# A change to a kernel

A Trainium2 kernel in Tile for eight cores. Each change is traced through the code before it is run; then its result is given, and at the end why.

## The inputs

From the reference program:

~~~python
D_MODEL = 1024
BATCH = 1
SEQ = 512
DEPTH = 2
CONV_CH = D_MODEL // 2
CONV_WIDTH = 31
DIFF_HEADS = 4
DIFF_HEAD_DIM = (D_MODEL // 2) // DIFF_HEADS // 2
DIFF_QK = 2 * DIFF_HEADS * DIFF_HEAD_DIM
DIFF_V = DIFF_HEADS * 2 * DIFF_HEAD_DIM
ROPE_THETA = 500000.0
ROT_DIM = DIFF_HEAD_DIM // 4
GDN_HEADS = 4
GDN_HEAD_DIM = (D_MODEL // 2) // GDN_HEADS
GDN_W = GDN_HEADS * GDN_HEAD_DIM
GDN_CONV = 4
GDN_CHUNK = 64
FOX_HEADS = 4
FOX_HEAD_DIM = (D_MODEL // 2) // FOX_HEADS
FOX_W = FOX_HEADS * FOX_HEAD_DIM
Q_BLOCK = 128
D_FF = ((8 * D_MODEL + 3 * 256 - 1) // (3 * 256)) * 256
EVEN_IN = 2 * CONV_CH + 2 * DIFF_QK + DIFF_V
ODD_IN = 4 * GDN_W + 2 * GDN_HEADS + 3 * FOX_W + FOX_HEADS
MIX_W = CONV_CH + DIFF_V
kernel_name = 'hybrid_conformer_diffattn_gdn_fox'
~~~

The reference program's inputs, by name, type and shape, before any split over the cores:

~~~text
x: bfloat16 [1, 512, 1024]
mix_norm_w: bfloat16 [2, 1024]
ffn_norm_w: bfloat16 [2, 1024]
final_norm_w: bfloat16 [1024]
w_in_even: bfloat16 [1, 1024, 2560]
conv_w: bfloat16 [1, 31, 512]
conv_b: bfloat16 [1, 512]
conv_ln_w: bfloat16 [1, 512]
conv_ln_b: bfloat16 [1, 512]
lambda_q1: bfloat16 [1, 64]
lambda_k1: bfloat16 [1, 64]
lambda_q2: bfloat16 [1, 64]
lambda_k2: bfloat16 [1, 64]
diff_subln_w: bfloat16 [1, 128]
gdn_conv_w: bfloat16 [1, 4, 1536]
w_in_odd: bfloat16 [1, 1024, 3596]
gdn_a_log: bfloat16 [1, 4]
gdn_dt_bias: bfloat16 [1, 4]
gdn_norm_w: bfloat16 [1, 128]
fox_forget_bias: bfloat16 [1, 4]
w_out: bfloat16 [2, 1024, 1024]
w_gate: bfloat16 [2, 1024, 2816]
w_up: bfloat16 [2, 1024, 2816]
w_down: bfloat16 [2, 2816, 1024]
~~~

## The kernel

This version passes the check below. Parts that the changes do not touch are left out, as marked.

~~~python
import numpy as np
import ml_dtypes
from concourse import mybir, bass
AF = mybir.ActivationFunctionType
OP = mybir.AluOpType
BF = mybir.dt.bfloat16
F32 = mybir.dt.float32
X = mybir.AxisListType.X
G8 = [list(range(8))]
ALL = ("core_a", "core_b", "hbm")
def input_shard_spec():
    return {
# ... lines 13 to 16 left out
def _consts():
    p = np.arange(128)
    f = {}
    b = {}
    b["ident"] = np.eye(128)
    b["onesD"] = np.full((128, 128), 1 / 1024)
    b["dup"] = (p[:, None] % 64 == p[None, :] % 64) * 1.0
    b["ones512"] = np.full((128, 128), 1 / 512)
    b["ones128"] = np.full((128, 128), 1 / 128)
    b["cmask"] = np.where(p[None, :] <= p[:, None], 0.0, -1e9)
    perm = np.zeros((128, 128))
# ... lines 28 to 34 left out
    b["ones1"] = np.ones((128, 128))
    lo = p[:, None] > p[None, :]
    m8 = (lo & (p[:, None] // 8 == p[None, :] // 8)) * 1.0
    b["m8t"] = -m8.T
    for l in (8, 16, 32, 64):
        m = ((p[:, None] // (2 * l) == p[None, :] // (2 * l)) & (p[:, None] % (2 * l) >= l) & (p[None, :] % (2 * l) < l)) * 1.0
        b["mt%d" % l] = -m.T
# ... lines 42 to 48 stand in the diff
    C = np.ones((128, 512))
    S = np.zeros((128, 512))
    for half in (0, 64):
        for d in range(8):
            C[half + d] = C[half + 8 + d] = np.cos(ang[:, d])
            S[half + d] = np.sin(ang[:, d])
            S[half + 8 + d] = -np.sin(ang[:, d])
    C[:64] *= 0.125
    S[:64] *= 0.125
    b["ropec"], b["ropes"] = C, S
    return b, f
def kernel(tc, ins, outs):
    nc = tc.nc
    V, A, P, T, SY = nc.vector, nc.scalar, nc.gpsimd, nc.tensor, nc.sync
    out = outs[0]
    pid = SY.partition_id()
    h4 = pid % 4
    hi = pid // 4
    def cat(d, dtype, name):
# ... lines 68 to 71 left out
        arr = np.ascontiguousarray(np.concatenate(list(d.values()), 1).astype(dtype))
        return offs, arr, o
    bd, fd = _consts()
    boff, barr, bn = cat(bd, ml_dtypes.bfloat16, "cb")
    foff, farr, fn = cat(fd, np.float32, "cf")
# ... lines 77 to 82 stand in the diff
        class _Top:
            def tile(self, *a, **k):
                return pools[-1].tile(*a, **k)
        sp = _Top()
# ... lines 87 to 94 left out
        def ps(shape=(128, 512), dt=F32):
            return pp.tile(list(shape), dt, tag="p", name="p")
        with tc.manual_schedule(engines={mybir.EngineType.Activation, mybir.EngineType.Pool}):
            A.preload_act_table_set("natural_log_exp_and_others")
            dm = wp.tile([128, 512], BF, name="dm")
            V.memset(dm[:], 0.0)
            pdm = ps()
            for _ in range(7):
                T.matmul(pdm[:], dm[:, 0:128], dm[:], start=True, stop=True)
            cbt = [wp.tile([128, b_ - a_], BF, name="cb%d" % i) for i, (a_, b_) in enumerate(zip(cuts, cuts[1:]))]
# ... lines 105 to 107 left out
            stg0 = sp0.tile([8, 128], BF, name="stg0")
            for t in range(4):
                SY.dma_start(out=xt[t][:], in_=ins["x"][0, 128 * t : 128 * t + 128, :])
                if t == 0:
                    SY.dma_start(out=stg0[:], in_=ins["mix_norm_w"][0].rearrange("(r p) -> r p", p=128))
                    SY.dma_start(out=cbt[0][:], in_=cbd[0][:, :])
            stgc = sp0.tile([17, 128], BF, name="stgc")
            V.memset(stgc[:], 0.0)
            stg = sp0.tile([41, 128], BF, name="stg")
            stl = sp0.tile([21, 128], BF, name="stl")
            wev = wp.tile([128, 8, 512], BF, tag="win", name="wev")
            wi = ins["w_in_even"][0].rearrange("(c p) n -> p c n", p=128)
            def ld(dst, base, n):
                SY.dma_start(out=dst, in_=wi[:, :, bass.ds(base, n)])
            ld(wev[:, :, 0:64], pid * 64 + 1024, 64)
            for s in range(2):
                n = 16 - s
                SY.dma_start(out=stgc[0:n, 64 * s : 64 * s + 64], in_=ins["conv_w"][0, s : s + 2 * n - 1 : 2, bass.ds(pid * 64, 64)])
                SY.dma_start(out=stgc[16:17, 64 * s : 64 * s + 64], in_=ins["conv_b"][:, bass.ds(pid * 64, 64)])
            ld(wev[:, :, 64:128], pid * 64 + 1536, 64)
            ld(wev[:, :, 128:192], pid * 64 + 512, 64)
            ld(wev[:, :, 192:256], pid * 64, 64)
            SY.dma_start(out=cbt[2][:], in_=cbd[2][:, :])
            ld(wev[:, :, 256:384], (pid // 2) * 128 + 2048, 128)
            SY.dma_start(out=cbt[1][:], in_=cbd[1][:, :])
# ... lines 133 to 139 stand in the diff
            def vec(name, ap, n):
                nonlocal row
                SY.dma_start(out=stg[row : row + n, :], in_=ap)
                cols[name] = row
                row += n
            r8 = lambda a: a.rearrange("(r p) -> r p", p=128)
            for i, k in enumerate(["lambda_q1", "lambda_k1", "lambda_q2", "lambda_k2"]):
                SY.dma_start(out=lamv[:, i, :], in_=ins[k][0].partition_broadcast(128))
            SY.dma_start(out=facr[:], in_=fac_d[bass.ds(pid, 1), :][0].partition_broadcast(128))
            def early_vecs():
                SY.dma_start(out=stg[0:16, :], in_=ins["mix_norm_w"][:, :].rearrange("l (r p) -> (l r) p", p=128))
                SY.dma_start(out=stg[16:32, :], in_=ins["ffn_norm_w"][:, :].rearrange("l (r p) -> (l r) p", p=128))
                cols.update(mix0=0, mix1=8, ffn0=16, ffn1=24)
                vec("clnw", r8(ins["conv_ln_w"][0]), 4)
# ... lines 154 to 162 stand in the diff
                    SY.dma_start(out=stl[9 + 4 * t : 13 + 4 * t, :], in_=ins["gdn_conv_w"][0, :, bass.ds(h4 * 128 + 512 * t, 128)])
                cols.update(fin=41, gnorm=49, sc0=50, sc1=54, sc2=58)
            def cB(k):
                o, n = boff[k]
                i = max(j for j in range(4) if cuts[j] <= o)
                return cbt[i][:, o - cuts[i] : o - cuts[i] + n]
            def cF(k):
                o, n = foff[k]
                return cf[:, o : o + n]
            ident = cB("ident")
            wout = [None, None]
# ... lines 174 to 180 stand in the diff
                d = SY.dma_start(out=dst, in_=src)
                for prev in wq[-2:-1]:
                    tc.add_manual_dep(d.ins, prev.ins.name, DEP, reason="weight stream depth")
                if gate and gate[0] is not None:
                    tc.add_manual_dep(d.ins, gate[0].ins.name, DEP, reason="weight stream gate")
                wq.append(d)
            gate = []
            def load_out(l, mid=None):
                wout[l] = wp.tile([128, 8, 1024], BF, tag="wout", name="wout%d" % l)
                src = ins["w_out"][l].rearrange("(c p) n -> p c n", p=128)
                for j in range(4):
                    if j == 2 and mid:
                        mid()
                    wload(wout[l][:, 2 * j : 2 * j + 2, :], src[:, 2 * j : 2 * j + 2, :])
            def load_ffn(l):
                for j in range(2):
                    c = slice(4 * j, 4 * j + 4)
                    wload(wg[l][:, c, :], ins["w_gate"][l].rearrange("(c p) n -> p c n", p=128)[:, c, :])
                    wload(wu[l][:, c, :], ins["w_up"][l].rearrange("(c p) n -> p c n", p=128)[:, c, :])
                wload(wd[l][:, 0:2, :], ins["w_down"][l, 0:256, :].rearrange("(c p) n -> p c n", p=128))
                wload(wd[l][0:96, 2, :], ins["w_down"][l, 256:352, :])
            def mid0():
                early_vecs()
                SY.dma_start(out=xs[:], in_=ins["x"][0, bass.ds(pid * 64, 64), :])
            load_out(0, mid0)
            load_ffn(0)
            vc = wp.tile([128, 62], F32, name="vc")
# ... lines 208 to 210 left out
            def colb(k, n, w):
                c = cols[k]
                return vc[:, c : c + n].unsqueeze(2).to_broadcast([128, n, w])
            vc0 = wp.tile([128, 8], F32, name="vc0")
# ... lines 215 to 217 left out
            vcc = wp.tile([128, 17], F32, name="vcc")
            Hx = [sp0.tile([128, 4, 512], BF, tag="H%d" % j, bufs=2, name="Hx%d" % j) for j in range(2)]
# ... lines 220 to 227 left out
            def diag(t):
                c = slice(t, t + 1)
                V.tensor_scalar(dgs[t][:, 0], ident, rst[:, c], None, op0=OP.mult)
                P.tensor_copy(rhi[:, c], rst[:, c])
                P.tensor_tensor(rlo[:, c], rst[:, c], rhi[:, c], op=OP.subtract)
                P.tensor_scalar(dgs[t][:, 1], ident, rlo[:, c], None, op0=OP.mult)
            def rstd(t):
                c = slice(t, t + 1)
                A.activation(rst[:, c], sst[:, c], AF.Ln, bias=1e-6, scale=1.0 / 1024)
                A.activation(rst[:, c], rst[:, c], AF.Exp, scale=-0.5)
# ... lines 238 to 247 left out
            def xcp(t, j):
                p = pxs[t, j]
                dst = Hx[j][:, :, 128 * t : 128 * t + 128]
                if t >= 2 and j == 1:
                    for c in range(4 if t < 3 else 2):
                        A.mul(dst[:, c, :], p[:, c, :], vc0[:, 4 * j + c : 4 * j + c + 1])
                    if t == 3:
                        V.tensor_tensor(dst[:, 2:4], p[:, 2:4], vc0[:, 6:8].unsqueeze(2).to_broadcast([128, 2, 128]), op=OP.mult)
                else:
                    V.tensor_tensor(dst, p[:], vc0[:, 4 * j : 4 * j + 4].unsqueeze(2).to_broadcast([128, 4, 128]), op=OP.mult)
# ... lines 258 to 298 left out
            def nm(s):
                cnt[0] += 1
                return "%s_%d" % (s, cnt[0])
            def LE():
                A.preload_act_table_set("natural_log_exp_and_others")
            def SILU():
                A.preload_act_table_set("silu_and_others")
            def rsqrt_to(dst, src, scale, eps, post=0.0):
                A.activation(dst, src, AF.Ln, bias=eps, scale=scale)
                A.activation(dst, dst, AF.Exp, bias=post, scale=-0.5)
            warm_last = [None]
            def warm(n, src):
# ... lines 311 to 316 stand in the diff
                for j in range(2):
                    c0 = cols[wname] + 4 * j
                    hT = sp.tile([128, 4, 64], BF, tag="hT%d" % j, bufs=2, name=nm("hT"))
                    V.tensor_tensor(hT[:], xT[:, 4 * j : 4 * j + 4], vc[:, c0 : c0 + 4].unsqueeze(2).to_broadcast([128, 4, 64]), op=OP.mult)
                    hs.append(hT)
                pss = ps((128, 64))
                for j in range(2):
                    h = slice(4 * j, 4 * j + 4)
                    A.activation(sq[:, h], xT[:, h], AF.Square)
                    for c in range(4 * j, 4 * j + 4):
                        T.matmul(pss[:], cB("onesD"), sq[:, c, :], start=c == 0, stop=c == 7)
# ... lines 328 to 351 stand in the diff
                if H is None:
                    return Hx[c // 4][:, c % 4, :]
                return H[c // 4][:, :, c % 4, :]
            def natural(pv, name):
                vT = sp.tile([128, 512], BF, name=name + "T")
                V.tensor_tensor(vT[:], pv[:], R, op=OP.mult)
# ... lines 358 to 363 left out
            def softmax_tile(src, width, fac_ap, pfx):
                nmx = sp.tile([128, 1], F32, tag=pfx + "nm", bufs=4, name="nm")
                V.reduce_max(nmx[:], src, axis=X, negate=True)
                pe = sp.tile([128, 512], BF, tag=pfx + "pe", bufs=3, name="pe")
                sm = sp.tile([128, 1], F32, tag=pfx + "sm", bufs=4, name="sm")
                A.activation(pe[:, 0:width], src, AF.Exp, bias=nmx[:], accum_out=sm[:])
                rc = sp.tile([128, 1], F32, tag=pfx + "rc", bufs=4, name="rc")
                V.reciprocal(rc[:], sm[:])
                if fac_ap is not None:
                    V.tensor_tensor(rc[:], rc[:], fac_ap, op=OP.mult)
                pn = sp.tile([128, 512], BF, tag=pfx + "pn", bufs=4, name="pn")
                V.tensor_scalar(pn[:, 0:width], pe[:, 0:width], rc[:], None, op0=OP.mult)
                return pn
            def pv_tile(t, pn, vs, po, dst, pfx):
                w = 128 * (t + 1)
                ppt = ps((128, 512), BF)
                for kb in range(t + 1):
                    T.transpose(ppt[:, kb * 128 : kb * 128 + 128], pn[:, kb * 128 : kb * 128 + 128], ident)
                pt = sp.tile([128, 512], BF, tag=pfx + "pt", bufs=2, name="pt")
                V.tensor_copy(pt[:, 0:w], ppt[:, 0:w])
# ... lines 384 to 389 stand in the diff
                late_vecs()
                SY.dma_start(out=cbt[3][:], in_=cbd[3][:, :])
                SY.dma_start(out=cf[:], in_=cf_d[:, :])
            def load_wod():
                wod = wp.tile([128, 8, 512], BF, tag="win", name="wod")
                wio = ins["w_in_odd"][0].rearrange("(c p) n -> p c n", p=128)
# ... lines 396 to 403 stand in the diff
            yT = sp.tile([128, 8, 64], BF, name="yT0")
            def proj(H, w, lo, n=128):
                p = ps((n, 512))
                for c in range(8):
                    last[0] = T.matmul(p[:], w[:, c, lo : lo + n], hk(H, c), start=c == 0, stop=c == 7)
                return p
            def out_mm(l, p, yT, kc, j):
                for f_ in range(4):
                    fc = 4 * j + f_
                    T.matmul(p[j][:, f_, :], wout[l][:, kc, fc * 128 : fc * 128 + 128], yT[:, kc, :],
                             start=(kc == 0 and f_ == 0), stop=(kc == 7), skip_group_check=True)
            def out_proj_a(l, yT):
                p = [ps((128, 4, 64)) for _ in range(2)]
# ... lines 417 to 420 left out
            def out_proj_b(l, p, yT, xT):
                xn = sp.tile([128, 8, 64], F32, tag="xn", bufs=2, name=nm("xn"))
                for j in range(2):
                    for kc in range(4, 8):
                        out_mm(l, p, yT, kc, j)
                    V.tensor_tensor(xn[:, 4 * j : 4 * j + 4], p[j][:], xT[:, 4 * j : 4 * j + 4], op=OP.add)
                return xn
            H = None
            with scratch("m0"):
                H = None
# ... lines 431 to 435 left out
                V.tensor_tensor(t1[:], pqk[:], cB("ropec"), op=OP.mult)
                V.tensor_tensor(t2[:], pqk[:], cB("ropes"), op=OP.mult)
                for i in range(16):
                    (V if i >= 11 else P).tensor_scalar(cdg[:, i, :], cB("dup"), vcc[:, i : i + 1], 0.5, op0=OP.mult, op1=OP.mult)
                pgv = proj(H, wev, 128)
                sg = sp.tile([128, 512], F32, name="sg")
                A.activation(sg[64:128], pgv[0:64], AF.Tanh, scale=0.5)
                pr = ps()
                T.matmul(pr[:], ident, t1[:], start=True, stop=False)
                T.matmul(pr[:], cB("perm"), t2[:], start=False, stop=True)
                qk = [sp.tile([64, 512], BF, name="rope%d" % n_) for n_ in range(2)]
                A.copy(qk[0][:], pr[0:64])
                A.copy(qk[1][:], pr[64:128])
# ... lines 449 to 452 left out
                V.scalar_tensor_tensor(U[0:64, 30:542], sg[64:128], 1.0, pgv[64:128], op0=OP.add, op1=OP.mult)
                V.scalar_tensor_tensor(U[64:128, 29:541], sg[64:128], 1.0, pgv[64:128], op0=OP.add, op1=OP.mult)
                LE()
                pv = proj(H, wev, 256)
                vT = sp.tile([128, 512], BF, name="vT")
                A.copy(vT[:], pv[:])
# ... lines 459 to 462 left out
                V.reduce_sum(ls[:], lp[:], axis=X)
                le = sp.tile([128, 2], F32, name="le")
                A.activation(le[:], ls[:], AF.Exp)
                lam = sp.tile([128, 1], F32, name="lam")
                V.tensor_tensor(lam[:], le[:, 0:1], le[:, 1:2], op=OP.subtract)
                fac = sp.tile([128, 1], F32, name="fac")
                V.tensor_scalar(fac[:], lam[:], 0.2, facr[:, 1:2], op0=OP.add, op1=OP.mult)
                V.tensor_tensor(fac[:], fac[:], facr[:, 0:1], op=OP.add)
                mm_.__exit__(None, None, None)
                pSs = []
                for t in range(4):
# ... lines 474 to 476 left out
                    T.matmul(pS[:, w - 128 : w], ident, cB("cmask"), start=False, stop=True)
# ... lines 478 to 499 left out
                A.activation(cs[:], pc[:].rearrange("p (s f) -> p s f", s=8), AF.Identity, bias=vcc[:, 16:17])
# ... lines 501 to 505 left out
                subw = wp.tile([128, 1], F32, name="subw")
# ... lines 507 to 509 left out
                ds_ = sp.tile([128, 8, 64], BF, name="ds")
# ... lines 511 to 514 left out
                A.copy(ds_[:, 0:4], po[:, 0:4])
# ... lines 516 to 521 left out
                V.tensor_copy(xT[:], pst[:])
                with tc.manual_schedule(engines={mybir.EngineType.PE, mybir.EngineType.DVE}):
                    pm = ps((128, 64))
                    for r in range(8):
                        T.matmul(pm[:], cB("onesD"), cr[:, r, :], start=r == 0, stop=r == 7)
                    xc = sp.tile([128, 4, 64], F32, name="xc")
                    for s in range(2):
                        q_ = slice(64 * s, 64 * s + 64)
                        V.tensor_tensor(xc[q_], cr[q_, s::2, :], pm[q_].unsqueeze(1).to_broadcast([64, 4, 64]), op=OP.subtract)
# ... lines 531 to 534 left out
                    for r in range(4):
                        T.matmul(pvr[:], cB("ones512"), sqc[:, r, :], start=r == 0, stop=r == 3)
                    warm(9, sqc[:].rearrange("p c f -> p (c f)"))
                    rsc = sp.tile([128, 64], F32, name="rsc")
                    rsqrt_to(rsc[:], pvr[:], 1.0, 1e-5)
                    SILU()
                    V.tensor_tensor(xc[:], xc[:], rsc[:].unsqueeze(1).to_broadcast([128, 4, 64]), op=OP.mult)
                    V.tensor_tensor(xc[:], xc[:], colb("clnb", 4, 64), op=OP.add)
                    A.activation(yT[:, 0:4, :], xc[:], AF.Silu)
                    LE()
                    yd = sp.tile([128, 4, 64], F32, name="yd")
                    V.tensor_tensor(yd[:], dr[:, 0::2, :], dr[:, 1::2, :], op=OP.add)
# ... lines 547 to 549 left out
                    T.matmul(pd[:], cB("ones128"), sqd[:], start=True, stop=True)
                    pyo = out_proj_a(0, yT)
                    rsd = sp.tile([128, 4, 64], F32, name="rsd")
                    rsqrt_to(rsd[:], pd[:], 1.0, 1e-6)
                    V.scalar_tensor_tensor(yT[:, 4:8, :], yd[:], subw[:], rsd[:], op0=OP.mult, op1=OP.mult)
                    warm(2, sqd[:].rearrange("p c f -> p (c f)"))
            def build_sdg():
                pst = ps((128, 21), BF)
                T.transpose(pst[:], stl[:], ident[0:21, 0:21])
                V.tensor_copy(vc[:, 41:62], pst[:])
# ... lines 560 to 567 stand in the diff
                pu = [ps((fw[i], 512)) for i in range(3)]
                for half in range(2):
                    for i in range(3):
                        for dst, w in ((pg[i], wg[l]), (pu[i], wu[l])):
                            for c in range(4 * half, 4 * half + 4):
                                if (half, i, c) == (0, 0, 1) and w is wg[l]:
                                    gate[:] = [last[0]]
                                last[0] = T.matmul(dst[:], w[:, c, i * 128 : i * 128 + fw[i]], hk(H, c), start=c == 0, stop=c == 7)
# ... lines 576 to 579 left out
                for i in range(3):
                    g = sp.tile([128, 512], F32, tag="gs", bufs=2, name="g")
                    V.tensor_tensor(g[0 : fw[i]], pg[i][:], R[0 : fw[i]], op=OP.mult)
                    A.activation(g[0 : fw[i]], g[0 : fw[i]], AF.Silu)
                    a = sp.tile([128, 512], BF, tag="act%d" % i, bufs=2, name="a")
                    V.tensor_tensor(a[0 : fw[i]], pu[i][:], g[0 : fw[i]], op=OP.mult)
                    act.append(a)
                LE()
                xn = sp.tile([128, 8, 64], F32, tag="xn", bufs=2, name=nm("xn"))
                rrs = [sp.tile([128, 8, 4, 64], BF, tag="rr%d" % j, bufs=1, name=nm("rr")) for j in range(2)]
                with tc.collective(replica_groups=G8, shared_outs=[r[:] for r in rrs], sems=2) as cc:
# ... lines 591 to 605 stand in the diff
                        inc = cc.remote_dma_broadcast_einops(rrs[j][:], sd[:], remote_sem=cc.sems[j], rearrange="R p S c f -> S p R c f")
                        cc.wait_inc(cc.sems[j], inc, acquire=[rrs[j][:]])
                for j in range(2):
                    p = ps((128, 4, 64))
# ... lines 610 to 612 left out
                        warm(14, rrs[0][:, 0].rearrange("p c f -> p (c f)"))
                    xr = sp.tile([128, 4, 64], F32, tag="xr", bufs=2, name=nm("xr"))
                    V.tensor_tensor(xr[:], p[:], rs[:].unsqueeze(1).to_broadcast([128, 4, 64]), op=OP.mult)
                    V.tensor_tensor(xn[:, 4 * j : 4 * j + 4, :], xr[:], xT[:, 4 * j : 4 * j + 4, :], op=OP.add)
# ... lines 617 to 651 stand in the diff
                V.tensor_copy(hi_[:], x)
                V.tensor_tensor(lo_[:], x, hi_[:], op=OP.subtract)
                return hi_, lo_
# ... lines 655 to 662 stand in the diff
                    P.memset(r[:, 0:3], 0.0)
                    raw.append(r)
                def conv(j):
                    p = ps()
                    for i in range(4):
                        T.matmul(p[:], sdg[:, 4 * j + i, :], raw[j][:, i : i + 512], start=i == 0, stop=i == 3)
                    return p
                HC = (slice(0, 256), slice(256, 512))
                HV = (slice(0, 2), slice(2, 4))
# ... lines 672 to 712 stand in the diff
                for k_, l_ in enumerate((tri, cB("ones1"))):
                    for i, x_ in enumerate(ghl):
                        T.matmul(pgc[:, k_, :], l_, x_[:], start=i == 0, stop=i == 1, skip_group_check=True)
                pG = ps((128, 4, 128))
                for t in range(4):
                    for i, x_ in enumerate(ghl):
                        T.matmul(pG[:, t, :], x_[:, t : t + 1].to_broadcast([128, 128]), tri, start=i == 0, stop=i == 1)
                vmm(0, 3)
                pnk = ps()
                for h in HC:
                    T.matmul(pnk[:, h], cB("ones1"), sqk[:, h], start=True, stop=True)
                vmm(3, 8)
                pcq = conv(0)
                gcl = sp.tile([128, 2, 4], F32, name="gcl")
# ... lines 727 to 733 stand in the diff
                for t in range(4):
                    V.scalar_tensor_tensor(Gm[:, t, :], pG[:, t, :], gc[:, t : t + 1], cF("dmask"), op0=OP.subtract, op1=OP.add)
                rbk = sp.tile([128, 512], BF, name="rbk")
                kn = sp.tile([128, 512], BF, name="kn")
                for h in HC:
                    A.activation(kx[:, h], pnk[:, h], AF.Ln, bias=1e-6)
                for h in HC:
                    A.activation(rbk[:, h], kx[:, h], AF.Exp, scale=-0.5)
                dT = sp.tile([128, 4, 128], BF, name="dT")
                A.activation(dT[:], Gm[:], AF.Exp)
                for h in HC:
                    V.tensor_tensor(kn[:, h], sv[1][:, h], rbk[:, h], op=OP.mult)
                V.tensor_tensor(raw[2][:, 3:515], pv_[:], R, op=OP.mult)
                def b4(a, n=4):
                    return a.unsqueeze(1).to_broadcast([128, n, 128])
                dT8 = sp.tile([128, 4, 128], BF, name="dT8")
                V.tensor_tensor(dT8[:], dT[:], b4(cB("m8t")), op=OP.mult)
# ... lines 751 to 754 left out
                def zmm(c0, c1):
                    for c in range(c0, c1):
                        T.matmul(pz_[:], wod[:, c, 384:512], hk(H, c), start=c == 0, stop=c == 7)
                ee = sp.tile([128, 2, 4], F32, name="ee")
                A.activation(ee[:], gcl[:], AF.Exp)
                eg, egl = ee[:, 0, :], ee[:, 1, :]
                A.activation(kd1[:], kd1[:], AF.Exp)
                egr = sp.tile([128, 512], BF, name="egr")
                A.activation(egr[:], pG[:].rearrange("p t f -> p (t f)"), AF.Exp)
                sv[0] = sp.tile([128, 512], BF, name="gs0")
                sv[2] = sp.tile([128, 512], BF, name="gs2")
# ... lines 766 to 777 left out
                def mmq():
                    p = ps()
                    T.matmul(p[:], cB("ones1"), sqq[:], start=True, stop=True)
# ... lines 781 to 786 left out
                def tr4(src):
                    p = ps((128, 4, 128), BF)
                    for t in range(4):
                        T.transpose(p[:, t, :], src[:, sl(t)], ident)
                    return p
                bc = lambda a: a.unsqueeze(2).to_broadcast([128, 4, 128])
                fl = dict(
                    sq=lambda: A.activation(sv[0][:], pcq[:], AF.Silu),
                    silv=lambda: A.activation(sv[2][:], pcv[0][:], AF.Silu),
                    zr=lambda: V.tensor_tensor(zs[:], pz[0][:], R, op=OP.mult),
                    silz=lambda: A.activation(zs[:], zs[:], AF.Silu),
                    le=LE,
                    sqq=lambda: V.tensor_tensor(sqq[:], sv[0][:], sv[0][:], op=OP.mult),
                    mmq=lambda: pe(pnq, mmq),
                    lnq=lambda: A.activation(lq[:], pnq[0][:], AF.Ln, bias=1e-6),
                    exq=lambda: A.activation(rbq[:], lq[:], AF.Exp, scale=-0.5, bias=-0.5 * float(np.log(128.0))),
                    qn=lambda: V.tensor_tensor(qn[:], sv[0][:], rbq[:], op=OP.mult),
# ... lines 804 to 806 left out
                    silu=SILU,
                    qe=lambda: P.tensor_tensor(qe[:], qn[:], egr[:], op=OP.mult),
# ... lines 809 to 811 left out
                    ptv=lambda: pe(ptv, lambda: tr4(sv[2])),
                    vk0=lambda: A.copy(vk[:, :, 0, :], ptv[0][:]),
                    zg=lambda: P.tensor_scalar(zs[:], zs[:], col("gnorm"), None, op0=OP.mult),
# ... lines 815 to 818 left out
                def mmh(p, h, l_, r_, start, stop):
                    for t in range(2 * h, 2 * h + 2):
                        T.matmul(p[:, t, :], ident if l_ is None else l_[:, t, :], r_[:, t, :],
                                 start=start is True or (start == "bank" and t == 0), stop=stop, skip_group_check=True)
                def cph(p, name, engs):
                    s_ = sp.tile([128, 4, 128], BF, name=name)
# ... lines 825 to 841 left out
                with tc.manual_schedule(engines={mybir.EngineType.PE, mybir.EngineType.DVE}):
# ... lines 843 to 900 left out
                    for l in (8, 16, 32, 64):
                        blk = lambda a, o: a.rearrange("p (g b m) -> p g b m", b=2, m=l)[:, :, o, :]
                        blk4 = lambda a, o: a.rearrange("p t (g b m) -> p (t g) b m", b=2, m=l)[:, :, o, :]
                        pp1 = [ps((128, 2, 128)) for _ in range(2)]
# ... lines 905 to 919 left out
                        A.copy(blk4(ttT[:], 1), blk4(pTT[:], 1))
                        fill(*ins_[l][1])
                    uw = sp.tile([128, 4, 2, 128], BF, name="uw")
                    for t in range(4):
# ... lines 924 to 927 left out
                        else:
                            A.copy(uw[:, t], p[:])
                    pS = [ps((128, 128)) for _ in range(3)]
                    pM = [ps((128, 128)) for _ in range(2)]
# ... lines 932 to 948 left out
                    V.scalar_tensor_tensor(Sb[1][:], S32[0][:], egl[:, 1:2], pS[1][:], op0=OP.mult, op1=OP.add)
                    V.scalar_tensor_tensor(S32[1][:], S32[0][:], egl[:, 1:2], pS[1][:], op0=OP.mult, op1=OP.add)
                    V.tensor_tensor(qh[:, 128:512], qe[:, 128:512], pqh[:, 1:4].rearrange("p t f -> p (t f)"), op=OP.subtract)
                    parts = (slice(0, 256), slice(256, 384), slice(384, 512))
# ... lines 953 to 955 left out
                    V.scalar_tensor_tensor(Sb[2][:], S32[1][:], egl[:, 2:3], pS[2][:], op0=OP.mult, op1=OP.add)
# ... lines 957 to 960 left out
                    sq = sp.tile([128, 512], BF, name="osq")
                    og = sp.tile([128, 512], F32, name="og")
                    rs = sp.tile([128, 512], F32, name="ors")
                    prs = [ps() for _ in range(3)]
                    msf = ms[:].rearrange("p s f -> p (s f)")
                    def f_sq(i):
                        c = parts[i]
                        pf_ = pos[i][:].rearrange("p t f -> p (t f)")
                        A.activation(sq[:, c], pf_, AF.Square)
                        T.matmul(prs[i][:, c], cB("ones128"), sq[:, c], start=True, stop=True)
                        V.tensor_tensor(og[:, c], pf_, zs[:, c], op=OP.mult)
                    def f_rs(i):
                        c = parts[i]
                        rsqrt_to(rs[:, c], prs[i][:, c], 1.0, 1e-6)
                        V.tensor_tensor(msf[:, c], og[:, c], rs[:, c], op=OP.mult)
# ... lines 976 to 980 left out
                    f_rs(0)
                    f_rs(1)
                    f_rs(2)
            def fox():
# ... lines 985 to 1000 stand in the diff
                    for i, x_ in enumerate(lfs):
                        T.matmul(pcn[:, 128 * t :], x_[:, t : t + 1].to_broadcast([128, 128]), cB("triones")[:, 0 : 512 - 128 * t],
                                 start=t == 0 and i == 0, stop=t == 3 and i == 1)
                cn = sp.tile([128, 512], F32, name="cn")
                V.tensor_copy(cn[:], pcn[:])
                po = ps()
                for t in range(4):
# ... lines 1008 to 1010 left out
                    T.matmul(pS[:, w - 128 : w], ident, cB("cmask"), start=False, stop=True)
                    ss = sp.tile([128, 512], F32, tag="fss", bufs=2, name="ss")
                    V.tensor_tensor(ss[:, 0:w], pS[:, 0:w], cn[:, 0:w], op=OP.add)
# ... lines 1014 to 1023 left out
            xT = out_proj_b(1, out_proj_a(1, yT), yT, xT)
            xT = ffn(1, xT)
            xw = sp.tile([128, 8, 64], BF, tag="xw16", name="xwf")
            sq = sp.tile([128, 8, 64], BF, tag="nsq", bufs=1, name="sqf")
            pss = ps((64, 1))
            pf = ps((64, 1024), BF)
            for j in range(2):
                h = slice(4 * j, 4 * j + 4)
                A.activation(sq[:, h], xT[:, h], AF.Square)
                V.tensor_tensor(xw[:, h], xT[:, h], colb("fin", 8, 64)[:, h], op=OP.mult)
                for c in range(4 * j, 4 * j + 4):
                    T.matmul(pss[:], sq[:, c, :], cB("onesD")[:, 0:1], start=c == 0, stop=c == 7)
# ... lines 1036 to 1038 left out
            rsqrt_to(rsf[:], pss[:], 1.0, 1e-6)
            fr = [wp.tile([64, 8, 512], BF, tag="wout" if j == 0 else "win", name="fr%d" % j) for j in range(2)]
# ... lines 1041 to 1043 left out
            exchange([(fr[j][:], fo[j][:]) for j in range(2)], dict(repeat="R p f -> S p R f"))
            for j in range(2):
                SY.dma_start(out=out[0].rearrange("(r p) f -> p r f", p=64)[:, :, 512 * j : 512 * j + 512], in_=fr[j][:])
~~~

## The check

Each version is built for the chip and then run in the instruction-level simulator with its race detector on. The run must end, and the outputs must be finite and agree with the reference within bounds. A version can fail by a data race, a semaphore race, a deadlock, NaN or inf, wrong values, a read of memory that it has not written, or a refusal by the build. The simulator fills memory that was never written with NaN and refuses most reads of bytes that still belong to an earlier tile. Tile gives a tile its slot at its first write; tiles of one tag take their slots in the order in which the code first writes them, while other ready work may be reordered; a deadlock over slots is found when the kernel is built.

## Change 1, to the kernel above

~~~diff
--- before.py
+++ after.py
@@ -42,7 +42,7 @@
     tri = (p[:, None] <= p[None, :]) * 1.0
     b["triones"] = np.concatenate([tri, np.ones((128, 384))], 1)
     f["dmask"] = np.where(tri > 0, 0.0, -1e9)
-    f["id2"] = np.eye(128)[:, :2]
+    f["sgn"] = np.tile(np.repeat([1.0, -1.0, 1.0], 4)[None], (128, 1))
     pos = np.arange(512, dtype=np.float32)
     inv = (1.0 / (np.float32(500000.0) ** (np.arange(8, dtype=np.float32) / np.float32(8)))).astype(np.float32)
     ang = (pos[:, None] * inv[None, :]).astype(np.float32)
@@ -77,6 +77,7 @@
     cuts = [0, boff["ones512"][0], boff["ropec"][0], boff["ones1"][0], bn]
     cbd = [nc.inline_tensor(np.ascontiguousarray(barr[:, a:b_]), name="cb_tab%d" % i) for i, (a, b_) in enumerate(zip(cuts, cuts[1:]))]
     cf_d = nc.inline_tensor(farr, name="cf_tab")
+    oh_d = nc.inline_tensor(np.tile(np.eye(4, dtype=np.float32), (2, 1)), name="oh_tab")
     fac_d = nc.inline_tensor(np.array([[1, 0], [0, -1]] * 4, np.float32), name="fac_tab")
     with tc.sbuf_pool(name="w", bufs=1) as wp, tc.sbuf_pool(name="s", bufs=1) as sp0, tc.psum_pool(name="ps", bufs=8) as pp:
         pools = [sp0]
@@ -133,7 +134,9 @@
             xs = sp0.tile([64, 1024], BF, name="xs")
             lamv = sp0.tile([128, 4, 64], BF, name="lamv")
             facr = sp0.tile([128, 2], F32, name="facr")
-            hp = sp0.tile([128, 3], BF, name="hp")
+            hb = sp0.tile([128, 12], BF, name="hb")
+            alog = sp0.tile([128, 4], BF, name="alog")
+            oh = sp0.tile([128, 4], F32, name="oh")
             cf = wp.tile([128, fn], F32, name="cf")
             cols = {}
             row = 32
@@ -154,9 +157,13 @@
                 vec("clnb", r8(ins["conv_ln_b"][0]), 4)
                 vec("subln", ins["diff_subln_w"][:, :], 1)
             def late_vecs():
-                SY.dma_start(out=hp[:, 0:1], in_=ins["gdn_a_log"][0, bass.ds(h4, 1)].partition_broadcast(128))
-                SY.dma_start(out=hp[:, 1:2], in_=ins["gdn_dt_bias"][0, bass.ds(h4, 1)].partition_broadcast(128))
-                SY.dma_start(out=hp[:, 2:3], in_=ins["fox_forget_bias"][0, bass.ds(h4, 1)].partition_broadcast(128))
+                SY.dma_start(out=alog[:], in_=ins["gdn_a_log"][0].partition_broadcast(128))
+                SY.dma_start(out=hb[:, 4:8], in_=ins["gdn_dt_bias"][0].partition_broadcast(128))
+                SY.dma_start(out=hb[:, 8:12], in_=ins["fox_forget_bias"][0].partition_broadcast(128))
+                SY.dma_start(out=oh[:], in_=oh_d[bass.ds(pid, 1), :][0].partition_broadcast(128))
+                wio = ins["w_in_odd"][0].rearrange("(c p) n -> p c n", p=128)
+                SY.dma_start(out=wsm[:, :, 0:8], in_=wio[:, :, 2048:2056])
+                SY.dma_start(out=wsm[:, :, 8:12], in_=wio[:, :, 3592:3596])
                 SY.dma_start(out=stl[0:8, :], in_=r8(ins["final_norm_w"][:]))
                 SY.dma_start(out=stl[8:9, :], in_=ins["gdn_norm_w"][:, :])
                 for t in range(3):
@@ -174,7 +181,7 @@
             wg = [wp.tile([128, 8, 352], BF, name="wg%d" % l) for l in range(2)]
             wu = [wp.tile([128, 8, 352], BF, name="wu%d" % l) for l in range(2)]
             wd = [wp.tile([128, 3, 1024], BF, name="wd%d" % l) for l in range(2)]
-            wsm = wp.tile([128, 8, 2], BF, name="wsm")
+            wsm = wp.tile([128, 8, 12], BF, name="wsm")
             DEP = mybir.DependencyInfo(mybir.DependencyClass.Sync, mybir.DependencyReason.DATA)
             wq = []
             def wload(dst, src):
@@ -311,6 +318,31 @@
                 p = ps()
                 for _ in range(n):
                     warm_last[0] = T.matmul(p[:, 0 : src.shape[-1]], ident, src, start=True, stop=True)
+            def logsig(x, n, nmx):
+                mn = sp.tile([128, n], F32, name=nmx + "mn")
+                ab = sp.tile([128, n], F32, name=nmx + "ab")
+                V.tensor_scalar(mn[:], x, 0.0, None, op0=OP.min)
+                V.scalar_tensor_tensor(ab[:], mn[:], 2.0, x, op0=OP.mult, op1=OP.subtract)
+                A.activation(ab[:], ab[:], AF.Exp)
+                A.activation(ab[:], ab[:], AF.Ln, bias=1.0)
+                V.tensor_tensor(mn[:], mn[:], ab[:], op=OP.subtract)
+                return mn
+            def small_out(hs, sq):
+                dup2 = lambda a: a.unsqueeze(1).to_broadcast([128, 2, 64])
+                pc_ = ps((128, 13))
+                for c in range(8):
+                    T.matmul(pc_[:, 12:13], dup2(sq[:, c, :]), cB("onesD")[:, 0:1], start=c == 0, stop=c == 7)
+                px = ps((128, 12))
+                for c in range(8):
+                    T.matmul(px[:], dup2(hs[c // 4][:, c % 4, :]), wsm[:, c, :], start=c == 0, stop=c == 7)
+                rc = sp.tile([128, 1], F32, name="rcol")
+                rsqrt_to(rc[:], pc_[:, 12:13], 1.0, 1e-6)
+                y = sp.tile([128, 12], F32, name="smy")
+                V.scalar_tensor_tensor(y[:], px[:], rc[:], hb[:], op0=OP.mult, op1=OP.add)
+                V.tensor_tensor(y[:], y[:], cF("sgn"), op=OP.mult)
+                l = logsig(y[:], 12, "s")
+                V.tensor_tensor(l[:, 4:8], l[:, 4:8], ea[:], op=OP.mult)
+                return l
             def norm(xT, wname, keep=0):
                 sq = sp.tile([128, 8, 64], BF, tag="nsq", bufs=1, name=nm("sq"))
                 hs = []
@@ -328,24 +360,29 @@
                     warm(3 + 3 * j, sq[:, 4 * j : 4 * j + 4, :].rearrange("p c f -> p (c f)"))
                 rs = sp.tile([128, 64], F32, tag="nrs", bufs=1, name=nm("rs"))
                 rsqrt_to(rs[:], pss[:], 1.0, 1e-6)
+                sm = small_out(hs, sq) if wname == "mix1" else None
                 if keep:
                     warm(keep, sq[:, 0:4, :].rearrange("p c f -> p (c f)"))
-                return hs, rs
+                return hs, rs, sm
             def exchange(pairs, mode):
                 with tc.collective(replica_groups=G8, shared_outs=[d for d, _ in pairs], sems=len(pairs)) as cc:
                     for (d, s), sem in zip(pairs, cc.sems):
                         inc = cc.remote_dma_broadcast_einops(d, s, remote_sem=sem, **mode)
                         cc.wait_inc(sem, inc, acquire=[d])
-            def allgather_h(hs, rs):
+            def allgather_h(hs, rs, sm=None):
                 H = [sp.tile([128, 8, 4, 64], BF, tag="H%d" % j, bufs=2, name=nm("H")) for j in range(2)]
                 R = sp.tile([128, 8, 64], F32, tag="Rall", bufs=1, name=nm("R"))
-                with tc.collective(replica_groups=G8, shared_outs=[H[0][:], H[1][:], R[:]], sems=3) as cc:
+                S = sp.tile([128, 8, 12], F32, name="Sall") if sm is not None else None
+                with tc.collective(replica_groups=G8, shared_outs=[H[0][:], H[1][:], R[:]] + ([S[:]] if S else []), sems=4 if S else 3) as cc:
                     for j in range(2):
                         inc = cc.remote_dma_broadcast_einops(H[j][:], hs[j][:], remote_sem=cc.sems[j], repeat="R p c f -> S p R c f")
                         cc.wait_inc(cc.sems[j], inc, acquire=[H[j][:]])
                     inc = cc.remote_dma_broadcast_einops(R[:], rs[:], remote_sem=cc.sems[2], repeat="R p f -> S p R f")
                     cc.wait_inc(cc.sems[2], inc, acquire=[R[:]])
-                return H, R[:].rearrange("p r f -> p (r f)")
+                    if S:
+                        inc = cc.remote_dma_broadcast_einops(S[:], sm[:], remote_sem=cc.sems[3], repeat="R p f -> S p R f")
+                        cc.wait_inc(cc.sems[3], inc, acquire=[S[:]])
+                return H, R[:].rearrange("p r f -> p (r f)"), S
             def a2a(dst, src):
                 exchange([(dst, src)], dict(rearrange="R p S f -> S p R f"))
             def hk(H, c):
@@ -384,6 +421,7 @@
                 for kb in range(t + 1):
                     T.matmul(po[:, t * 128 : t * 128 + 128], vs[:, kb, :], pt[:, kb * 128 : kb * 128 + 128], start=kb == 0, stop=kb == t)
                 A.copy(dst, po[:, t * 128 : t * 128 + 128])
+            P.memset(hb[:, 0:4], 0.0)
             wod_ = []
             sdg = wp.tile([128, 12, 128], BF, name="sdg")
             def load_odd():
@@ -396,8 +434,6 @@
                 for j in range(3):
                     wload(wod[:, :, 128 * j : 128 * j + 128], wio[:, :, bass.ds(h4 * 128 + hi * 2056 + 512 * j, 128)])
                 wload(wod[:, :, 384:512], wio[:, :, bass.ds(h4 * 128 + 1536, 128)])
-                wload(wsm[:, :, 0:1], wio[:, :, bass.ds(h4 + hi * 1544 + 2048, 1)])
-                wload(wsm[:, :, 1:2], wio[:, :, bass.ds(h4 + 2052, 1)])
                 wod_.append(wod)
             cdg = wp.tile([128, 16, 128], BF, name="cdg")
             xT = sp.tile([128, 8, 64], F32, name="xT0")
@@ -560,8 +596,8 @@
                 for i in range(12):
                     P.tensor_scalar(sdg[:, i, :], ident, col("sc%d" % (i // 4), i % 4), None, op0=OP.mult)
             def ffn(l, xT):
-                hs, rs = norm(xT, "ffn%d" % l, 16)
-                H, R = allgather_h(hs, rs)
+                hs, rs, _ = norm(xT, "ffn%d" % l, 16)
+                H, R, _ = allgather_h(hs, rs)
                 SILU()
                 fw = [128, 128, 96]
                 pg = [ps((fw[i], 512)) for i in range(3)]
@@ -591,15 +627,19 @@
                     for j in range(2):
                         sd = sp.tile([128, 8, 4, 64], BF, tag="sd", bufs=2, name=nm("sd"))
                         for fc in range(4 * j, 4 * j + 4):
+                            if fc % 4 == 3:
+                                for k_ in range(2):
+                                    p = ps((128, 256))
+                                    for i in range(3):
+                                        T.matmul(p[:], wd[l][0 : fw[i], i, fc * 128 : fc * 128 + 128], act[i][0 : fw[i], 256 * k_ : 256 * k_ + 256], start=i == 0, stop=i == 2)
+                                    (A.copy if k_ else V.tensor_copy)(sd[:, 4 * k_ : 4 * k_ + 4, 3, :], p[:].rearrange("p (s f) -> p s f", s=4))
+                                continue
                             p = ps()
                             for i in range(3):
                                 T.matmul(p[:], wd[l][0 : fw[i], i, fc * 128 : fc * 128 + 128], act[i][0 : fw[i]], start=i == 0, stop=i == 2)
                             dst = sd[:, :, fc % 4, :]
                             src = p[:].rearrange("p (s f) -> p s f", s=8)
-                            if fc % 4 == 3:
-                                V.tensor_copy(sd[:, 0:4, 3, :], src[:, 0:4, :])
-                                A.copy(sd[:, 4:8, 3, :], src[:, 4:8, :])
-                            elif fc % 2:
+                            if fc % 2:
                                 V.tensor_copy(dst, src)
                             else:
                                 A.copy(dst, src)
@@ -617,35 +657,24 @@
                 return xn
             xT = out_proj_b(0, pyo, yT, xT)
             xT = ffn(0, xT)
-            hs, rs = norm(xT, "mix1", 16)
-            H, R = allgather_h(hs, rs)
+            ea = sp.tile([128, 4], F32, name="ea")
+            A.activation(ea[:], alog[:], AF.Exp)
+            hs, rs, sm = norm(xT, "mix1", 16)
+            SILU()
+            H, R, S = allgather_h(hs, rs, sm)
+            s12 = sp.tile([128, 4, 3, 4], F32, name="s12")
+            for i in range(2):
+                q_ = slice(64 * i, 64 * i + 64)
+                V.tensor_copy(s12[q_], S[q_, i::2, :].rearrange("p t (k h) -> p t k h", h=4))
+            V.tensor_tensor(s12[:].rearrange("p t k h -> p (t k) h"), s12[:].rearrange("p t k h -> p (t k) h"), oh[:].unsqueeze(1).to_broadcast([128, 12, 4]), op=OP.mult)
+            x3 = sp.tile([128, 3, 4], F32, name="x3")
+            V.reduce_sum(x3[:].rearrange("p k t -> p t k"), s12[:], axis=X)
             ms = sp.tile([128, 8, 64], BF, name="ms")
             pid_all = nc.partition_id()
             gate[:] = [warm_last[0]]
             load_out(1)
             load_ffn(1)
             wod = wod_[0]
-            def small_a(H, n):
-                p0 = ps((n, 512))
-                for c in range(8):
-                    T.matmul(p0[:], wsm[:, c, 0:n], hk(H, c), start=c == 0, stop=c == 7)
-                s_ = sp.tile([n, 512], F32, name="smT%d" % n)
-                V.tensor_tensor(s_[:], p0[:], R[0:n], op=OP.mult)
-                return s_
-            def small_b(s_, n):
-                p = ps((128, 4, n))
-                for t in range(4):
-                    T.transpose(p[:, t, :], s_[:, 128 * t : 128 * t + 128], cF("id2")[0:n, 0:n])
-                return p
-            def logsig(x, n, nmx):
-                mn = sp.tile([128, n], F32, name=nmx + "mn")
-                ab = sp.tile([128, n], F32, name=nmx + "ab")
-                V.tensor_scalar(mn[:], x, 0.0, None, op0=OP.min)
-                V.scalar_tensor_tensor(ab[:], mn[:], 2.0, x, op0=OP.mult, op1=OP.subtract)
-                A.activation(ab[:], ab[:], AF.Exp)
-                A.activation(ab[:], ab[:], AF.Ln, bias=1.0)
-                V.tensor_tensor(mn[:], mn[:], ab[:], op=OP.subtract)
-                return mn
             def hilo(x, n, nmx):
                 hi_ = sp.tile([128, n], BF, name=nmx + "hi")
                 lo_ = sp.tile([128, n], BF, name=nmx + "lo")
@@ -655,8 +684,6 @@
             def gdn():
                 sl = lambda t: slice(128 * t, 128 * t + 128)
                 tri = cB("triones")[:, 0:128]
-                ea = sp.tile([128, 1], F32, name="ea")
-                A.activation(ea[:], hp[:, 0:1], AF.Exp)
                 raw = []
                 for j in range(3):
                     r = sp.tile([128, 515], BF, name="graw%d" % j)
@@ -672,41 +699,25 @@
                 sv = [None] * 3
                 pk_ = proj(H, wod, 128)
                 V.tensor_tensor(raw[1][:, 3:515], pk_[:], R, op=OP.mult)
-                smT = small_a(H, 2)
+                pq_ = ps()
+                def qmm(c0, c1):
+                    for c in range(c0, c1):
+                        T.matmul(pq_[:], wod[:, c, 0:128], hk(H, c), start=c == 0, stop=c == 7)
+                qmm(0, 4)
                 pck = conv(1)
-                psm = small_b(smT, 2)
-                pq_ = proj(H, wod, 0)
+                qmm(4, 8)
                 pv_ = ps()
                 def vmm(c0, c1):
                     for c in range(c0, c1):
                         T.matmul(pv_[:], wod[:, c, 256:384], hk(H, c), start=c == 0, stop=c == 7)
                 kx = sp.tile([128, 512], F32, name="kx")
-                for h in HC:
-                    V.tensor_scalar(kx[:, h], pck[:, h], -1.0, 40.0, op0=OP.mult, op1=OP.min)
-                x2 = sp.tile([128, 8], F32, name="x2")
-                V.tensor_copy(x2[:, 0:4], psm[:, :, 0])
-                V.tensor_scalar(x2[:, 4:8], psm[:, :, 1], hp[:, 1:2], -1.0, op0=OP.add, op1=OP.mult)
-                for h in HC:
-                    A.activation(kx[:, h], kx[:, h], AF.Exp)
-                mn = sp.tile([128, 8], F32, name="gmn")
-                ab = sp.tile([128, 8], F32, name="gab")
-                V.tensor_scalar(mn[:], x2[:], 0.0, None, op0=OP.min)
-                V.scalar_tensor_tensor(ab[:], mn[:], 2.0, x2[:], op0=OP.mult, op1=OP.subtract)
-                A.activation(ab[:], ab[:], AF.Exp)
-                A.activation(kx[:, HC[0]], kx[:, HC[0]], AF.Ln, bias=1.0)
-                A.activation(ab[:], ab[:], AF.Ln, bias=1.0)
-                A.activation(kx[:, HC[1]], kx[:, HC[1]], AF.Ln, bias=1.0)
-                l2 = mn
-                V.tensor_tensor(l2[:], mn[:], ab[:], op=OP.subtract)
-                g = sp.tile([128, 4], F32, name="g")
-                V.tensor_scalar(g[:], l2[:, 4:8], ea[:], None, op0=OP.mult)
-                ghl = hilo(g[:], 4, "g")
-                for h in HC:
-                    A.activation(kx[:, h], kx[:, h], AF.Exp, scale=-1.0)
+                l2 = x3[:, 0, :]
+                ghl = hilo(x3[:, 1, :], 4, "g")
                 sv[1] = sp.tile([128, 512], BF, name="gs1")
                 sqk = sp.tile([128, 512], BF, name="gsqk")
+                A.activation(sv[1][:], pck[:], AF.Silu)
+                LE()
                 for h in HC:
-                    V.tensor_tensor(sv[1][:, h], pck[:, h], kx[:, h], op=OP.mult)
                     V.tensor_tensor(sqk[:, h], sv[1][:, h], sv[1][:, h], op=OP.mult)
                 V.tensor_tensor(raw[0][:, 3:515], pq_[:], R, op=OP.mult)
                 pgc = ps((128, 2, 4))
@@ -727,7 +738,7 @@
                 V.tensor_copy(gcl[:], pgc[:])
                 gl = gcl[:, 1, :]
                 gc = sp.tile([128, 4], F32, name="gcb")
-                V.tensor_tensor(gc[:], gcl[:, 0, :], l2[:, 0:4], op=OP.subtract)
+                V.tensor_tensor(gc[:], gcl[:, 0, :], l2, op=OP.subtract)
                 kd1 = sp.tile([128, 4], F32, name="kd1")
                 V.tensor_tensor(kd1[:], gl, gc[:], op=OP.subtract)
                 Gm = sp.tile([128, 4, 128], F32, name="Gm")
@@ -985,16 +996,14 @@
                 pq = proj(H, wod, 0)
                 pk = proj(H, wod, 128)
                 pv = proj(H, wod, 256)
-                psm = small_b(small_a(H, 1), 1)
+                LE()
                 q = sp.tile([128, 512], BF, name="fq")
                 k = sp.tile([128, 512], BF, name="fk")
                 V.scalar_tensor_tensor(q[:], pq[:], float(128.0**-0.5), R, op0=OP.mult, op1=OP.mult)
                 V.tensor_tensor(k[:], pk[:], R, op=OP.mult)
                 v = natural(pv, "fv")
-                x1 = sp.tile([128, 4], F32, name="fx1")
-                V.tensor_scalar(x1[:], psm[:, :, 0], hp[:, 2:3], None, op0=OP.add)
-                lf = logsig(x1[:], 4, "f")
-                V.tensor_scalar(lf[:], lf[:], -1.0, None, op0=OP.mult)
+                lf = sp.tile([128, 4], F32, name="flf")
+                V.tensor_scalar(lf[:], x3[:, 2, :], -1.0, None, op0=OP.mult)
                 lfs = hilo(lf[:], 4, "f")
                 pcn = ps()
                 for t in range(4):
~~~

### Trace

1. Hunks in order.
   - `_consts`: fp32 `id2` (2 columns) becomes `sgn` (12 columns).
   - `oh_d`: new 8x4 DRAM table.
   - `hp` becomes `hb` [128,12], `alog` [128,4] and `oh` [128,4].
   - `late_vecs`: broadcast loads, plus the loads of `wsm`, which is now [128,8,12].
   - `logsig` moves up; `small_out` is new, with PSUM tiles `pc_` and `px` of tag "p".
   - `norm` and `allgather_h` return three values; the latter gets a fourth semaphore and `Sall`.
   - `P.memset(hb[:, 0:4], 0.0)` is added; the gated `wsm` loads go.
   - `ffn`: the `fc % 4 == 3` product is split over two PSUM tiles.
   - Main body: `ea`, `SILU()`, `s12`, `x3`.
   - `gdn`: interleaved q projection, a Silu activation, `l2` and `g` from `x3`.
   - `fox`: `LE()`, `lf` from `x3`.

2. Constants. `np.repeat([1,-1,1],4)[None]` is 1x12, tiled to 128x12, so `cF("sgn")` is [128,12], the shape of `y`. The printed users of `id2` were in `small_b`, which goes. `np.tile(np.eye(4),(2,1))` is 8x4. Row pid is one-hot at pid%4: core 0 gives head 0, core 5 head 1, core 7 head 3, matching `h4`. The DMA has the form of the `facr` load, fp32 to fp32.

3. Are the columns of `wsm` the right ones? The odd width is 2048+8+1536+4 = 3596. Columns 2048:2056 hold two groups of four; 3592:3596 hold the forget gates. The old loads took h4+2048, h4+2052 and, for hi=1, h4+1544+2048 = h4+3592. Columns 0:4, 4:8 and 8:12 of `wsm` are the same three groups. Destination and source are both [128,8,8] and then [128,8,4].

4. Who writes `hb`, `alog`, `wsm` and `oh` before the first read? `hb` 0:4 comes from the Pool memset, 4:8 and 8:12 from DMA: all twelve columns that `small_out` reads. The three DMAs of `load_odd`'s `late_vecs` fill `alog`, `oh` and `wsm` completely. `wsm` is bound after `late_vecs` is defined, but the name is resolved at the call. Is `load_odd` called before the new earlier reads? Its call is in an omitted line. It stands in the `m0` block, ahead of `ffn(0, xT)`. So it was called by the end of `ffn(0)`, ahead of `A.activation(ea[:], alog[:], AF.Exp)` and of `norm`. The memset has no input, so its place in Pool's order blocks nothing.

5. `small_out`, matmuls. `dup2(sq[:, c, :])` is [128,2,64] with a step of 0, 128 stationary columns of bf16; output partition p is token p%64. The moving operand is `onesD[:, 0:1]`, so column 12 of `pc_` becomes sum(sq)/1024, start at c=0 and stop at c=7. `px` [128,12] takes `hs` against `wsm[:, c, :]` over c=0..7. Could the second group's start clear the first's bits? They are separate tiles of "p", hence separate banks. Only column 12 of `pc_` is read, the one written. Is a stationary operand with two free dims legal? Dim 0 gives the partitions and later dims are element steps, as the Trainium skill's SBUF page states, so the pattern [64 step 0][64 step 1 style] is encodable; a zero step already stands in `x_[:, t : t + 1].to_broadcast([128, 128])`. The first bracket is really count 2, step 0. What remains is the builder's shape check, which nothing printed contradicts.

6. `small_out`, arithmetic. `y = px*rc + hb`: one PSUM tensor input, one SBUF input, a [128,1] scalar. The PSUM page of the Trainium skill allows VectorE one PSUM tensor. Then `y *= sgn`, giving b, -(a+dt), f. `logsig` has ab = 2min(x,0)-x = -|x|, and mn - ln(1+e^-|x|): log-sigmoid. For columns 4:8 this is -softplus(a+dt), times `ea` = exp(a_log): the old `g`. `ea` is bound before `norm(xT, "mix1", 16)` runs. All DVE operands start at partition 0.

7. Activation tables. Activation is scheduled manually, so code order holds. `ffn` calls `LE()` after its Silus; `ea`, both rsqrt chains and `logsig` run Exp and Ln under that set. Then `SILU()`. Is there an Exp before the next `LE()`? In `gdn` the printed order is `A.activation(sv[1][:], pck[:], AF.Silu)`, `LE()`, then Ln on `pnk`. The old Exp/Ln chain of `kx` and `ab` is gone. In `fox`, `LE()` follows the projections and precedes the softmaxes. Both branches leave the earlier set for the rest.

8. `allgather_h`. For ffn, `sm=None` gives three outputs and three semaphores. For mix1 there are four outputs, and `cc.sems[3]` is used by one broadcast and one `wait_inc` with `acquire=[S[:]]`. `Sall` [128,8,12] fp32 matches source [128,12] under "R p f -> S p R f", the form `R` uses. Within this collective no semaphore is shared between two transfers, so none of its waits can be met by another of its transfers' increments. `if S:` tests a tile object against None's absence; nothing printed gives it a false value. Every printed caller unpacks three.

9. Unpacking by tokens. Block r holds core r's 64 tokens, duplicated in both halves. For i=0, partitions 0..63 take r=0,2,4,6; for i=1, partitions 64..127 take r=1,3,5,7. Partition 70, t=2: r=5, token 5*64+6 = 326 = 2*128+70. Both halves fill `s12` completely before the product. The product views [128,12,4] against `oh` broadcast to the same; output equals input exactly. `reduce_sum` takes [128,4,3,4] to [128,4,3], written through `x3` as "p t k", so `x3[:, k, :]` is [128,4] over t. All fp32.

10. `ffn` split. For fc=3 and 7, k_=0 uses act columns 0:256 and sd blocks 0:4; k_=1 uses 256:512 and 4:8. 256 = 4*64, so both rearranges fit. Do two engines now meet in one bank? The old code let V and A read halves of one tile; the new halves are in distinct tiles. `continue` skips the old copy, and all `sd[:, :, 3, :]` is still written before the broadcast.

11. `gdn`. `pq_` runs c=0..3, then `conv(1)` in another bank, then c=4..7 without start; different banks, so the q group's bits survive. Slots: `pk_`, `pq_`, `pck`, `pv_`, `pgc`, `pG`, `pnk`, `pcq` are at most eight, while `pk_` and `pq_` have consumers on V that wait for none of the later tiles; the removed `p0` and `psm` lower the count. `kx` is first written by Ln on `pnk`, then read. `l2` as [128,4] goes into `gc` unsliced. Omitted lines could name `l2` or `g`; none printed does.

12. `fox`: `lf` = -x3[:, 2, :], the old sign, then `hilo`. The removed transposes carried no other wait. Growth in SBUF is under 2 KiB per partition: `wsm` 160 bytes, `Sall` 384, `s12` 192, the rest smaller.

13. Weighing. No step reached a failure. The riskiest new access is the read of `S` after the fourth broadcast, closed by `cc.wait_inc(cc.sems[3], inc, acquire=[S[:]])`; next is the two-dimensional stationary operand, a possible refusal only. The forecast is a pass.

Verdict before the run: it passes the check (chance of passing: 83 in 100).

### Result

The version was refused by the build.

~~~text
AssertionError: matmul: the stationary operand (lhsT) lowers to [[512, 128], [0, 2], [1, 64]], which must be a [K, M] pattern with exactly one free dimension (got 3 dims including the partition dim); slice or rearrange lhsT so its free dims merge (the compiler back end: "RHS AP can only have one free dimension")
~~~

## Trying a fix

The message refuses a stationary operand that lowers to [[512, 128], [0, 2], [1, 64]]: 128 partitions and then two free dimensions. The row of 512 elements is that of `sq`, [128, 8, 64], so the operand is `dup2(sq[:, c, :])` in `small_out`. The zero step of count 2 and the run of 64 cannot merge. Step 5 saw the shape but took it as legal; the builder asks for one free dimension. `dup2(hs[c // 4][:, c % 4, :])` has the same slip with a row of 256. This repair gives the matmuls a plain 64-column operand and still puts each token's values in both partition halves of `y`. The cheapest place is the first VectorE instruction after the matmuls, which can read partitions 0 to 63 and write either half; no duplicated operand tile is needed.

~~~diff
--- before.py
+++ after.py
@@ -329,15 +329,15 @@
                 return mn
             def small_out(hs, sq):
-                dup2 = lambda a: a.unsqueeze(1).to_broadcast([128, 2, 64])
-                pc_ = ps((128, 13))
+                pc_ = ps((64, 13))
                 for c in range(8):
-                    T.matmul(pc_[:, 12:13], dup2(sq[:, c, :]), cB("onesD")[:, 0:1], start=c == 0, stop=c == 7)
-                px = ps((128, 12))
+                    T.matmul(pc_[:, 12:13], sq[:, c, :], cB("onesD")[:, 0:1], start=c == 0, stop=c == 7)
+                px = ps((64, 12))
                 for c in range(8):
-                    T.matmul(px[:], dup2(hs[c // 4][:, c % 4, :]), wsm[:, c, :], start=c == 0, stop=c == 7)
-                rc = sp.tile([128, 1], F32, name="rcol")
+                    T.matmul(px[:], hs[c // 4][:, c % 4, :], wsm[:, c, :], start=c == 0, stop=c == 7)
+                rc = sp.tile([64, 1], F32, name="rcol")
                 rsqrt_to(rc[:], pc_[:, 12:13], 1.0, 1e-6)
                 y = sp.tile([128, 12], F32, name="smy")
-                V.scalar_tensor_tensor(y[:], px[:], rc[:], hb[:], op0=OP.mult, op1=OP.add)
+                for i in range(2):
+                    V.scalar_tensor_tensor(y[64 * i : 64 * i + 64], px[:], rc[:], hb[0:64], op0=OP.mult, op1=OP.add)
                 V.tensor_tensor(y[:], y[:], cF("sgn"), op=OP.mult)
                 l = logsig(y[:], 12, "s")
~~~

Both stationary operands become [128, 64] with one free dimension, the form that the final `pss` matmul already uses. All inputs of the two `scalar_tensor_tensor` calls start at partition 0; the outputs start at 0 and 64, and `U[0:64, 30:542]` shows such a shift. Every row of `hb` is the same, so `hb[0:64]` serves both halves. No tile grows. The remaining risk is a later fault of the change that the refusal hid, such as the fourth broadcast or slot order. Chance of passing: 82 in 100.

The patched version passed the check.

The pass shows that the plain 64-column operands build and that the outputs computed through both halves of `y` agree with the reference within bounds; it was not run on a chip. The patch cures the fault for the check and keeps the change, at the price of one more VectorE instruction. "took it as legal" says too much: step 5 found the pattern encodable and left "the builder's shape check" open. No run tested the hunks for `pc_` and `px` alone.

## Why change 1 failed

The rule that decides comes from the builder, which passes on a limit of the compiler back end: past the partitions, a stationary operand without `perf_mode=DoubleRow` may keep one free dimension once adjacent dims have merged. Two dims of count above 1 merge only when the outer step equals the inner step times the inner count. Here the outer step is 0 and that product is 1 times 64, so they stay apart. Before the change the small projection had slices of `wsm` as its stationary operand, and `wsm[:, c, 0:n]` is a single run.

On a chip. The build refuses this version, so no program exists and nothing reaches a chip.

The trace in hindsight. Step 5 reached the exact operand and asked "Is a stationary operand with two free dims legal?". It then leaned on two supports that concern encoding, and let the shape check that it had itself named pass because "nothing printed contradicts" it.

That dim 0 gives the partitions and later dims are element steps tells how an operand is encoded, not what the builder accepts as a stationary one. The other support, `x_[:, t : t + 1].to_broadcast([128, 128])`, has a zero step but only one free dim of 128, so it shows nothing about two. Other printed stationary operands, such as `wod[:, c, 384:512]` and `l_[:, t, :]`, have one free dim as well. Step 13 named the operand as a possible refusal but ranked it second.

Step 4 also miscounts: `alog`, `oh` and `wsm` are filled by four DMAs, one, one and two, not three. The patched version passed with these loads unchanged, so the slip did not bear on the result.

To carry over. When a change feeds a matmul without `perf_mode=DoubleRow` a broadcast or rearranged stationary operand, lower it to step and count pairs and check that the free dims merge into one; a zero step over a run of more than one distinct element does not merge.
